# A change to a kernel

A Trainium2 kernel in raw Bass. Each change is traced through the code before it is run; then its result is given, and at the end why.

## The inputs

From the reference program:

~~~python
D_MODEL = 1024
BATCH = 1
SEQ = 512
DEPTH = 2
N_MEM = 256
NORM_EPS = 1e-6
ROPE_THETA = 500000.0
HEAD_DIM = 64
ROT_DIM = HEAD_DIM // 4
BLOCK = 128
LRU_WIDTH = D_MODEL
LRU_HEADS = 4
LRU_HEAD_DIM = LRU_WIDTH // LRU_HEADS
CONV_WIDTH = 4
LRU_C = 8.0
B_HEADS = 8
B_WIDTH = B_HEADS * HEAD_DIM
DILATED_PATTERN = ((128, 1), (512, 4), (2048, 16))
C_HEADS = 16
C_KV_HEADS = 2
C_WINDOW = 128
C_Q_WIDTH = C_HEADS * HEAD_DIM
C_KV_WIDTH = C_KV_HEADS * HEAD_DIM
C_QKV = C_Q_WIDTH + 2 * C_KV_WIDTH
XA_HEADS = 4
XA_HEAD_DIM = 128
XA_WIDTH = XA_HEADS * XA_HEAD_DIM
D_FF = -(-8 * D_MODEL // (3 * 256)) * 256
AB_IN = 2 * LRU_WIDTH + 3 * B_WIDTH
AB_SPLITS = (LRU_WIDTH, 2 * LRU_WIDTH, 2 * LRU_WIDTH + B_WIDTH, 2 * LRU_WIDTH + 2 * B_WIDTH)
AB_OUT = LRU_WIDTH + B_WIDTH
N_EVEN = (DEPTH + 1) // 2
N_ODD = DEPTH // 2
NEG = -1e30
kernel_name = "hybrid_rglru_dilated_swa_sink_block"
~~~

The reference program's inputs, by name, type and shape:

~~~text
x: float32 [1, 512, 1024]
mem: float32 [1, 256, 1024]
mix_norm: float32 [2, 1024]
ab_w_in: float32 [1, 1024, 3584]
lru_conv_w: float32 [1, 4, 1024]
lru_conv_b: float32 [1, 1024]
lru_wa: float32 [1, 4, 256, 256]
lru_ba: float32 [1, 4, 256]
lru_wx: float32 [1, 4, 256, 256]
lru_bx: float32 [1, 4, 256]
lru_lambda: float32 [1, 1024]
ab_w_out: float32 [1, 1536, 1024]
c_w_qkv: float32 [1, 1024, 1280]
c_b_qkv: float32 [1, 1280]
c_sinks: float32 [1, 16]
c_w_out: float32 [1, 1024, 1024]
c_b_out: float32 [1, 1024]
xa_norm: float32 [2, 1024]
xa_mem_norm: float32 [2, 1024]
xa_wq: float32 [2, 1024, 512]
xa_wkv: float32 [2, 1024, 1024]
xa_wo: float32 [2, 512, 1024]
ffn_norm: float32 [2, 1024]
ffn_w_gate_up: float32 [2, 1024, 5632]
ffn_w_down: float32 [2, 2816, 1024]
final_norm: float32 [1024]
~~~

## The kernel

This version passes the check below. Parts that the changes do not touch are left out, as marked.

~~~python
import concourse.bass as bass
from concourse import mybir
from contextlib import ExitStack
F32 = mybir.dt.float32
F32R = mybir.dt.float32r
ALU = mybir.AluOpType
ACT = mybir.ActivationFunctionType
AX = mybir.AxisListType
P = 128
T = 512
D = 1024
DB = D // P
TB = T // P
M = 256
MB = M // P
LRU_HEADS = 4
B_HEADS = 8
C_HEADS = 16
HD = 64
XH = 4
D_FF = 2816
EPS = 1e-6
LRU_C = 8.0
CONV = 4
NEG = -1e30
BANK = 512
SLOTS = 4
CHUNK = (12, 10)
STAGES = [("in_x", 2, 4), ("in_q", 1, 4), ("gates", 4, 1), ("in_k", 1, 4),
          ("in_v", 1, 4), ("mixer", 2, 6), ("out0", 2, 6)]
for _l in (0, 1):
    if _l:
        STAGES += [("qkv_q0", 1, 4), ("qkv_kv", 1, 2), ("window", 2, 4), ("out1", 2, 4)]
    STAGES += [(f"xq{_l}", 1, 4), (f"xattn{_l}", 2, 2), (f"xo{_l}", 2, 2),
               (f"up{_l}0", CHUNK[0] // 2, 4), (f"down{_l}0", 2, CHUNK[0] // 2),
               (f"up{_l}1", CHUNK[1] // 2, 4), (f"down{_l}1", 2, CHUNK[1] // 2)]
GROUP0, UNIT0, GROUPS = {}, {}, {}
_g = _u = 0
for _n, _ng, _nu in STAGES:
    GROUP0[_n], UNIT0[_n], GROUPS[_n] = _g, _u, _ng
    _g += _ng
    _u += _ng * _nu
UNITS = _u
LAST_BY_TOKEN = 3
OUT0_ROWS = (4, 0, 1, 2, 3, 5)
STEPS, Y_UNITS = 12, 8
PAIRS, Q_UNITS = C_HEADS // 2, 4
PACKS = ((0, 1, 2, 8), (3, 4, 5), (6, 7))
PACK0 = 64
SPREAD1 = (PACK0 + 176, PACK0 + 48, 32)
# ... lines 51 to 56 stand in the diff
                                                ("ba", DB), ("bx", DB), ("lam", DB), ("b_qkv", 10), ("b_out", DB),
                                                ("sinks", C_HEADS), ("eps", 1)]:
    COL[_n] = _c
    _c += _w
NCOL = _c
FIRST_TURN = {2: 2, 4: 3, 6: 4, 7: 5}
WARM = 18
QUARTERS = 4
def split_turns(second, end):
    if end - second == 2:
        return {-1: end, 2: end + 1, 3: end + 2, 5: end + 3, 7: end + 4, DB: end + 6}
    return {-1: second + 3, 0: min(second + 4, end + 2), 1: min(second + 5, end + 2), 2: min(second + 6, end + 2),
            3: end + 2, 5: end + 3, 7: end + 4, DB: end + 6}
def xattn_plan():
    return dict(scores=[(i, 0, M, M * i) for i in range(TB)], reduces=[(0, TB, M)], probs=[(M * i, M) for i in range(TB)],
                turns=[(M * i + P * j, BANK * j + P * i) for j in range(MB) for i in range(TB)],
                t_width=MB * BANK, values=[(j, BANK * j, 0, T, j == 0) for j in range(MB)], width=TB * M)
def window_plan():
    chunks = ((0, 1), (2, 3))
    first = [max(i - 1, 0) for i in range(TB)]
    wide = [P * (i - first[i] + 1) for i in range(TB)]
    start = [sum(wide[:i]) for i in range(TB)]
    blocks = [[(i, j, start[i] + P * (j - first[i])) for i in c for j in range(first[i], i + 1)] for c in chunks]
    return dict(chunks=chunks, first=first, wide=wide, start=start, base=[start[c[0]] for c in chunks], blocks=blocks,
                c_wide=[P * len(b) for b in blocks], width=sum(wide))
def mixer_plan():
    chunks = ((0, 1), (2,), (3,))
    start = [P * i * (i + 1) // 2 for i in range(TB)]
    blocks = [[(i, j, start[i] + P * j) for i in c for j in range(i + 1)] for c in chunks]
    return dict(chunks=chunks, start=start, base=[start[c[0]] for c in chunks], blocks=blocks,
                c_wide=[P * len(b) for b in blocks], width=10 * P)
def trunk(nc, x, mem, w_in, w_gates, w_out0, w_qkv, w_out1, xa_wq, xa_wkv, xa_wo, w_gate_up, w_down,
          vectors, gains, mask0, mask1, rope_cos, rope_sin, identity, out):
    ctx = ExitStack()
    with ctx:
        base = 16512
        top = [base]
        def at(name, shape, dt, offset):
            return nc.alloc_sbuf_tensor_at(name, shape, dt, offset=offset)
# ... lines 96 to 105 left out
        z_const = zone(0)
# ... lines 107 to 112 left out
        f_hi = at("f_hi", [P, CHUNK[0], T], F32R, z_fh)
        f_lo = at("f_lo", [P, CHUNK[0], T], F32R, z_fl)
        lru_r = at("lru_r", [P, DB, T], F32, z_fh)
        lru_a = at("lru_a", [P, DB, T], F32, z_fl)
        mem_hi = [at("mem_hi0", [P, DB, M], F32R, z_y), f_hi[:, 8:12, :].rearrange("p a (b n) -> p (a b) n", n=M)]
        mem_lo = [at("mem_lo0", [P, DB, M], F32R, z_y + 8192), f_lo[:, 8:12, :].rearrange("p a (b n) -> p (a b) n", n=M)]
        xc = at("xc", [P, DB, T], F32, z_x)
        q1 = at("q1", [P, DB, T], F32, z_x)
        ff_g = at("ff_g", [P, 2, T], F32, z_y)
        ff_u = at("ff_u", [P, 2, T], F32, z_y + 4096)
        pack = [at(f"pack{i}", [P, T], F32, z_y + 2048 * i) for i in range(2)]
        rope1 = [at(f"rope1_{i}", [P, T], F32, z_y + 4096 + 2048 * i) for i in range(2)]
        mem_x1 = at("mem_x1", [P, DB, M], F32, z_y + 8192)
        mem_x0 = at("mem_x0", [P, DB, M], F32, z_v)
        mem_sq = at("mem_sq", [P, DB, M], F32, z_y + 8192)
        q0 = at("q0", [P, 4, T], F32, z_q)
        qx_hi, qx_lo = at("qx_hi", [P, 4, T], F32R, z_v), at("qx_lo", [P, 4, T], F32R, z_q)
        mk_hi, mk_lo = at("mk_hi", [P, XH, M], F32R, z_k), at("mk_lo", [P, XH, M], F32R, z_mk)
        mv_hi, mv_lo = at("mv_hi", [P, MB, 512], F32R, z_k + 4096), at("mv_lo", [P, MB, 512], F32R, z_mv)
        xpad = [at(f"xpad{i}", [P, T + CONV], F32, z_k + 2080 * i) for i in range(2)]
        k0 = at("k0", [P, 4, T], F32, z_k)
        k1 = at("k1", [P, 2, T], F32, z_k)
        m1 = at("m1", [P, 2 * TB * P], F32, z_k + 4096)
        rope0 = [at(f"rope0_{i}", [P, T], F32, z_fh + 2048 * (8 + i)) for i in range(2)]
        pack0 = [at(f"pack0_{i}", [P, T], F32, o) for i, o in enumerate((z_fh + 2048 * 11, z_fl + 2048 * 8))]
        m0 = at("m0", [P, TB * P], F32, z_fl + 2048 * 11)
        v0 = at("v0", [P, TB, 512], F32, z_v)
        k1_in = at("k1_in", [P, T], F32, z_v)
        v1_t = at("v1_t", [P, T], F32, z_v + 2048)
        v1 = at("v1", [P, TB, P], F32, z_v + 4096)
        mk = at("mk", [P, XH, M], F32, z_mk)
        mv = at("mv", [P, MB, 512], F32, z_mv)
        gate_i = at("gate_i", [P, 2, T], F32, z_mk)
        lru_d = at("lru_d", [P, 4, T], F32, z_mk)
        y_in = at("y_in", [P, 2, T], F32, z_mv)
        gain = at("gain", [P, D], F32, z_x + 8192)
        row_sq = at("row_sq", [P, 2 * TB, BANK], F32, z_zh)
        y_out = at("y_out", [P, TB, D], F32, z_zl)
        sq = at("sq", [P, 2, T], F32, z_const)
# ... lines 152 to 158 stand in the diff
        neg_sinks = at("neg_sinks", [P, C_HEADS], F32, z_small + 32)
        root = at("root", [P, 1], F32, z_small + 4640)
        stat = at("stat", [P, 3, 6, TB], F32, z_small + 256)
        cos_t = at("cos_t", [P, T], F32, z_small + 544)
        sin_t = at("sin_t", [P, T], F32, z_small + 2592)
        rms_tok = at("rms_tok", [P, 2 * TB], F32, z_small + 4672)
# ... lines 165 to 170 stand in the diff
        def bank(group, m):
            return (group % 2) * 4 + m
        def sem(name):
            return ctx.enter_context(nc.semaphore(name))
        def v(name, m=0, n=1):
            return vec[:, COL[name] + m:COL[name] + m + n]
        s_ident, s_vec, s_rope, s_mask = [sem(n) for n in ("s_ident", "s_vec", "s_rope", "s_mask")]
        s_x = [sem(f"s_x_quarter{i}") for i in range(QUARTERS)]
        s_mem = sem("s_mem")
        s_raw = [sem(f"s_raw{i}") for i in range(SLOTS)]
        s_begun = sem("s_weight_begun")
        s_hi = sem("s_weight_hi")
        s_lo = sem("s_weight_lo")
        s_used = sem("s_weight_used")
        s_free = [sem("s_banks_free0"), sem("s_banks_free1")]
        s_done = {n: sem(f"s_done_{n}") for n, _, _ in STAGES if n[:2] not in ("up", "do") and "attn" not in n and n not in ("mixer", "window")}
        s_done |= {n: sem(f"s_done_{n}") for n in ("down00", "down01", "down10")}
        s_ff = sem("s_ff_tiles")
        s_ff_gate, s_ff_silu, s_ff_up = sem("s_ff_gate"), sem("s_ff_silu"), sem("s_ff_up")
        s_ff_prod, s_ff_hi, s_ff_lo = sem("s_ff_prod"), sem("s_ff_hi"), sem("s_ff_lo")
# ... lines 191 to 196 stand in the diff
        s_rms = sem("s_rms")
        s_tok_sum, s_tok_rms, s_tok = sem("s_token_sum"), sem("s_token_rms"), sem("s_token_rstd")
        s_qk = sem("s_qk_scaled")
        s_rstd = sem("s_rstd")
        s_dve, s_act = sem("s_dve_chain"), sem("s_act_chain")
        s_const = sem("s_const")
        s_xp, s_c0, s_xc = sem("s_x_scaled"), sem("s_conv_first"), sem("s_conv")
        s_xch, s_xcl = sem("s_conv_hi"), sem("s_conv_lo")
        s_y_done, s_y, s_yg = sem("s_y_done"), sem("s_y_scaled"), sem("s_gelu")
        s_sp_e, s_sp = sem("s_exp_lambda"), sem("s_softplus")
        s_gate, s_gx = sem("s_gate_i"), sem("s_gated_input")
        s_at, s_lq, s_ls = sem("s_decay"), sem("s_one_minus_a2"), sem("s_input_scale")
        s_rec, s_rech, s_recl = sem("s_rec"), sem("s_rec_hi"), sem("s_rec_lo")
        s_v0 = sem("s_v0")
        s_qkv1, s_qkv1b, s_q1_done = sem("s_qkv1"), sem("s_qkv1_biased"), sem("s_q1_done")
        s_pack, s_spread = [sem(f"s_pack{i}") for i in range(3)], [sem(f"s_spread{i}") for i in range(3)]
        s_rot = sem("s_packs_rotated")
        s_v1p, s_v1 = sem("s_v1_turned"), sem("s_v1")
        s_ms, s_mem_sum = sem("s_mem_rms"), sem("s_mem_sum")
        s_mh, s_ml = sem("s_mem_hi"), sem("s_mem_lo")
        s_xh, s_xl = sem("s_cross_hi"), sem("s_cross_lo")
        s_pth = sem("s_prob_turned_hi")
        s_rows, s_fin_o = [sem("s_rows_left"), sem("s_rows_right")], [sem("s_final_left"), sem("s_final_right")]
        s_gained, s_mean = sem("s_left_gained"), sem("s_left_mean")
        s_out = sem("s_out")
        ATTN = {}
        for name in ("xattn0", "xattn1"):
            a = dict(name=name, heads=XH, **xattn_plan())
            a["bank"] = lambda i, g=GROUP0[name]: (i + 4 * (g % 2)) % 8
            a["o_banks"] = [a["bank"](i) for i in (6, 7)]
            a["prob"] = [at(f"prob_{name}{i}", [P, a["width"]], F32, z_zh + 4 * a["width"] * i) for i in range(3)]
            z_turned = z_zh + 12 * a["width"]
            homes = [z_turned, z_turned + 8 * a["t_width"], z_x]
            a["prob_th"] = [at(f"prob_th_{name}{i}", [P, a["t_width"]], F32R, o) for i, o in enumerate(homes)]
            a["prob_tl"] = [at(f"prob_tl_{name}{i}", [P, a["t_width"]], F32R, o + 4 * a["t_width"]) for i, o in enumerate(homes)]
            assert z_turned + 16 * a["t_width"] <= z_raw
            for s in ("scores", "max", "read", "exp", "rden", "prob", "turned", "pt", "head", "o_hi", "o_lo",
                      "filler", "filled"):
# ... lines 235 to 242 left out
        mx["prob"] = [at(f"prob_mixer{n}", [P, mx["width"]], F32, o)
                      for n, o in enumerate(early + early[:2] + [z_zh + 4 * wide, z_zh + 5 * wide])]
        early = [z_fl + wide, z_fl + 2 * wide]
        mx["prob_t"] = [at(f"prob_t_mixer{n}", [P, mx["width"]], F32, o)
                        for n, o in enumerate(early + early + [z_zh + wide * i for i in range(4)])]
# ... lines 248 to 269 left out
        wn["prob"] = [at(f"prob_window{n}", [P, wn["width"]], F32, o) for n, o in enumerate(homes)]
# ... lines 271 to 293 left out
        def _(sp):
# ... lines 295 to 331 left out
            def keys_rest():
                sp.wait_ge(s_qkv1b, 5)
                for e, r in enumerate((slice(0, HD - ROT), slice(HD + ROT, P))):
                    for half, to in enumerate((slice(0, HD - ROT), slice(HD + ROT, P))):
# ... lines 336 to 404 left out
        def _(pool):
            def normalise(a, n):
                pool.wait_ge(a["s_rden"], n + 1)
                for i, (c, w) in enumerate(a["probs"]):
# ... lines 409 to 489 left out
        def _(pe):
# ... lines 491 to 497 left out
            def group(g_static, g, u0_static, u0, units, rhs, done, n=T, before=None, hook=None, first=0, last=None,
                      attention_told=False, only=False, hook_at=None):
                for j in range(first, units if last is None else last):
# ... lines 501 to 507 left out
                    half = (u0_static + j) % SLOTS
                    for x_, (m, kk) in enumerate(order):
                        k = 2 * j + kk
                        if before and m == 0:
                            before(k)
                        if hook and (j, x_) == (hook_at or (min(2, units - 1), 4)):
                            hook()
                        hi, lo = rhs(k)
                        ins = product(ps[:, bank(g_static, m), 0:n], half, kk, P * m, P * (m + 1), hi, lo,
                                      k == 0, k == 2 * units - 1, x_ == 0 and not (attention_told and j == 0))
                        if j == units - 1 and kk == 1:
                            ins.then_inc(done, 1)
            def stage(name, units, rhs, done, ready=None, norm=None, first=0):
                g0, u0, ng = GROUP0[name], UNIT0[name], GROUPS[name]
                hook = (lambda: (memory_sum if norm == "mem" else norm_sum)(norm, g0 + 1)) if norm else None
                group(g0, g0, u0, u0, units, rhs, done, before=ready, hook=hook, first=first, only=ng == 1,
                      hook_at={"mix0": (3, 2), "mem": (3, 4)}.get(norm))
                if norm == "mem":
                    pe.wait_ge(s_ms, 7)
                elif norm and ng > 1:
                    pe.wait_ge(s_rms, NORM[norm] + 1)
                if norm == "mix0":
                    pe.wait_ge(s_tok_rms, 1)
                rest, at_g, at_u = ng - 1, g0 + 1, u0 + units
                def body(i):
                    for s in range(2):
                        group(at_g + s, at_g + s + 2 * i, at_u + units * s, at_u + units * s + 2 * units * i,
                              units, rhs, done)
                if 2 * units % SLOTS == 0:
                    if rest // 2:
                        loop(pe, rest // 2, body)
                    if rest % 2:
                        group(at_g + rest - 1, at_g + rest - 1, at_u + units * (rest - 1),
                              at_u + units * (rest - 1), units, rhs, done)
                else:
                    for s in range(rest):
                        group(at_g + s, at_g + s, at_u + units * s, at_u + units * s, units, rhs, done)
            def ahead(name, units, rhs, done, ready, told=True):
                g0, u0 = GROUP0[name], UNIT0[name]
# ... lines 547 to 553 stand in the diff
                    for t in range(TB):
                        ins = pe.matmul(ps[:, bank(g, 2), t:t + 1], acc[:, t * P:(t + 1) * P], ones[:, 0:1],
                                        start=True, stop=True)
                    ins.then_inc(s_tok_sum, 1)
                if norm[:2] == "xa":
                    for t in range(TB):
# ... lines 560 to 565 stand in the diff
                pe.wait_ge(s_ms, 5)
                pe.wait_ge(s_free[g % 2], free_needed(g))
                pe.matmul(ps[:, bank(g, 2), 0:M], ones[:], mem_rstd[:], start=True, stop=True)
                for t in range(MB):
                    ins = pe.matmul(ps[:, bank(g, 3), t:t + 1], mem_rstd[:, t * P:(t + 1) * P], ones[:, 0:1],
                                    start=True, stop=True)
                ins.then_inc(s_mem_sum, 1)
            def z(k):
                return z_hi[:, k, :], z_lo[:, k, :]
            def f(k):
                return f_hi[:, k, :], f_lo[:, k, :]
            def z_ready(norm):
                return lambda k: pe.wait_ge(s_zl, NORM[norm] * DB + k + 1)
            def attention(a, l, fill, next_unit):
                g = GROUP0[a["name"]]
                pe.wait_ge(s_free[g % 2], free_needed(g))
                def scores(n):
                    if n == 0:
                        pe.wait_ge(s_xl, 8 * l + 2)
                    pe.wait_ge(s_xl, 8 * l + 2 + n + 1)
                    if n >= 2:
                        pe.wait_ge(a["s_read"], n - 1)
                    b0 = BANK * (a["bank"](0) + 2 * (n % 2))
                    for i, k0_, nk, c in a["scores"]:
                        o = flat[:, b0 + c:b0 + c + nk]
                        qh, ql = qx_hi[:, n, i * P:(i + 1) * P], qx_lo[:, n, i * P:(i + 1) * P]
                        kh, kl = mk_hi[:, n, k0_:k0_ + nk], mk_lo[:, n, k0_:k0_ + nk]
                        ins = pe.matmul(o, qh, kh, start=True, stop=False)
                        if n == 0 and i == 0:
                            ins.then_inc(s_used, 1)
                        pe.matmul(o, qh, kl, start=False, stop=False)
                        ins = pe.matmul(o, ql, kh, start=False, stop=True)
                    ins.then_inc(a["s_scores"], 1)
                def turns(n):
                    pe.wait_ge(a["s_prob"], n + 1)
                    if n >= 1:
                        pe.wait_ge(a["s_pt"], 2 * n)
                    t0 = a["bank"](4) * BANK
# ... lines 604 to 675 left out
            pe.wait_ge(s_const, 1)
            def warm(count):
                for _ in range(count):
                    pe.matmul(ps[:, 3, 0:P], ones[:], ones[:], start=True, stop=True)
            warm(WARM)
            stage("in_x", 4, z, s_done["in_x"], ready=z_ready("mix0"), norm="mix0")
            stage("in_q", 4, z, s_done["in_q"], norm="mem")
# ... lines 683 to 687 left out
            def values_by_token():
                g, u0 = GROUP0["in_v"], UNIT0["in_v"]
                pe.wait_ge(s_free[g % 2], free_needed(g))
                for j in range(4):
                    pe.wait_ge(s_lo, u0 + j + 1)
                    slot = (u0 + j) % SLOTS
                    for t in range(TB):
                        o = ps[:, bank(g, t), :]
# ... lines 696 to 722 left out
            def mixer_turns(p, e, c):
# ... lines 724 to 732 left out
                for x_, (i, j, src) in enumerate(mx["blocks"][c]):
# ... lines 734 to 736 left out
            def mixer_values(p):
# ... lines 738 to 742 left out
                for x_, (i, j, src) in enumerate(blocks):
# ... lines 744 to 788 left out
            for l in (0, 1):
                if l:
                    stage("qkv_q0", 4, z, s_done["qkv_q0"], ready=z_ready("mix1"), norm="mix1")
                    pe.wait_ge(s_rms, NORM["mix1"] + 1)
                    g, u0 = GROUP0["qkv_kv"], UNIT0["qkv_kv"]
                    pe.wait_ge(s_free[g % 2], free_needed(g))
                    for j in range(2):
                        pe.wait_ge(s_lo, u0 + j + 1)
                        half = (u0 + j) % SLOTS
                        for m in range(2):
                            for q_ in range(4):
                                k = 4 * j + q_
                                c0 = 256 * (q_ // 2) + P * m
                                ins = product(ps[:, bank(g, m), :], half, q_ % 2, c0, c0 + P, *z(k), k == 0, k == DB - 1,
# ... lines 803 to 821 left out
                    def window_turns(p, e, c):
# ... lines 823 to 830 left out
                        for x_, (i, j, src) in enumerate(wn["blocks"][c]):
# ... lines 832 to 834 left out
                    def window_values(p):
# ... lines 836 to 840 left out
                        for x_, (i, j, src) in enumerate(blocks):
# ... lines 842 to 939 left out
                stage(f"xq{l}", 4, z, s_done[f"xq{l}"], ready=z_ready(f"xa{l}"), norm=f"xa{l}")
# ... lines 941 to 944 left out
                for c in range(2):
                    stage(f"up{l}{c}", 4, z, s_ff, ready=z_ready(f"ffn{l}") if c == 0 else None,
                          norm=f"ffn{l}" if c == 0 else None)
# ... lines 948 to 952 left out
            def turn_residual(half):
                pe.wait_ge(s_free[(last_g + half) % 2], free_needed(last_g + half))
                for t in range(TB):
                    for m in range(4):
                        pe.matmul(ps[:, bank(last_g + half, t), P * m:P * (m + 1)], h[:, 4 * half + m, P * t:P * (t + 1)],
                                  ident[:], start=m == 0, stop=False, is_transpose=True, skip_group_check=True)
            def rows_of_unit(half, j, t):
                u = last_u + last_units * half + j
                o = ps[:, bank(last_g + half, t), :]
# ... lines 962 to 987 left out
        def _(dve):
# ... lines 989 to 991 left out
            def low_part(u, u_static):
                slot = u_static % SLOTS
                dve.wait_ge(s_hi, u + 1)
                dve.tensor_tensor(w_lo[:, slot], raw[:, slot], w_hi[:, slot].bitcast(F32), ALU.subtract).then_inc(s_lo, 1)
            def low_to(u1):
                for u in range(told[0], min(u1, UNITS)):
                    low_part(u, u)
                told[0] = max(told[0], min(u1, UNITS))
            def residual(norm, done, bias=None, group0=0, norm_next=True, units=()):
                turn = split_turns(*units) if done else {}
                def low(m):
                    dve.wait_ge(s_zh, NORM[norm] * DB + m + 1)
                    dve.scalar_tensor_tensor(z_lo[:, m, :], h[:, m, :], v(f"g_{norm}", m), z_hi[:, m, :].bitcast(F32),
                                             ALU.mult, ALU.subtract).then_inc(s_zl, 1)
                    dve.wait_ge(s_sq, NORM[norm] * DB + m + 1)
                    if m == 0:
                        ins = dve.tensor_copy(acc[:], sq[:, 0, :])
                    else:
                        ins = dve.tensor_tensor(acc[:], acc[:], sq[:, m % 2, :], ALU.add)
                    if m == DB - 1:
                        ins.then_inc(s_acc, 1)
                    else:
                        link(ins)
                if done:
                    low_to(turn[-1])
                for m in range(DB if done else 0):
                    dve.wait_ge(done, m + 1)
                    b = bank(group0 + m // 4, m % 4)
                    if bias:
                        ins = dve.scalar_tensor_tensor(h[:, m, :], ps[:, b, :], v(bias, m), h[:, m, :], ALU.add, ALU.add)
                    else:
                        ins = dve.tensor_tensor(h[:, m, :], ps[:, b, :], h[:, m, :], ALU.add)
                    link(ins)
                    dve.nop().then_inc(s_free[b // 4], 1)
                    if norm_next:
                        dve.nop().then_inc(s_h, 1)
                        if m:
                            low(m - 1)
                    low_to(turn.get(m, 0))
                if norm_next:
                    for m in range(DB - 1 if done else 0, DB):
# ... lines 1033 to 1038 stand in the diff
                dve.wait_ge(s_rms, NORM[norm] + 1)
                if norm[:2] == "xa":
                    link(dve.reciprocal(rms_q[:, TB:], rms_q[:, TB:]))
                    dve.tensor_scalar(rms_q[:, 0:TB], rms_q[:, TB:], P ** -0.5, None, ALU.mult).then_inc(s_rstd, 1)
                else:
                    dve.reciprocal(rstd[:], sq[:, 0, :]).then_inc(s_rstd, 1)
                dve.wait_ge(s_rstd, NORM[norm] + 1)
            def scaled(dst, g, m, done, count, free=1):
                dve.wait_ge(done, count)
                b = bank(g, m)
                link(dve.tensor_tensor(dst, ps[:, b, :], rstd[:], ALU.mult))
                dve.nop().then_inc(s_free[b // 4], free)
            def rotate(rows, tmp, tiles):
                r = slice(0, 32 * tiles)
                swap = list(range(8, 16)) + list(range(8)) + list(range(24, 32)) + list(range(16, 24))
                link(dve.stream_shuffle(tmp[0][r, :], rows[r, :], swap))
                dve.tensor_tensor(tmp[1][r, :], rows[r, :], cos_t[r, :], ALU.mult)
                link(dve.tensor_tensor(tmp[0][r, :], tmp[0][r, :], sin_t[r, :], ALU.mult))
                dve.tensor_tensor(rows[r, :], tmp[1][r, :], tmp[0][r, :], ALU.add).then_inc(s_rot, 1)
            def memory_squares():
                dve.wait_ge(s_ms, 4)
                for n in (4, 2):
                    link(dve.tensor_tensor(mem_sq[:, 0:n, :], mem_sq[:, 0:n, :], mem_sq[:, n:2 * n, :], ALU.add))
                dve.tensor_tensor(mem_rstd[:], mem_sq[:, 0, :], mem_sq[:, 1, :], ALU.add).then_inc(s_ms, 1)
            def memory_one_over_rms():
                dve.wait_ge(s_ms, 7)
                link(dve.reciprocal(mem_rstd[:], mem_rstd[:]))
                link(dve.reciprocal(small[:, 0:2], small[:, 2:4]))
            def memory_low(l, tiles=range(DB)):
                for m in tiles:
                    dve.wait_ge(s_mh, DB * l + m + 1)
                    dve.scalar_tensor_tensor(mem_lo[l][:, m, :], (mem_x0, mem_x1)[l][:, m, :], v(f"g_mem{l}", m),
                                             mem_hi[l][:, m, :].bitcast(F32), ALU.mult, ALU.subtract).then_inc(s_ml, 1)
            def keys_scaled(a):
                for n in range(XH):
                    dve.wait_ge(a["s_filler"], n // 2 + 1)
                    dve.tensor_tensor(mk[:, n, :], ps[:, a["k_banks"][n // 2], (n % 2) * M:(n % 2 + 1) * M], mem_rstd[:],
                                      ALU.mult).then_inc(a["s_filled"], 1)
            def keys_low(l):
                for b in range(2):
                    dve.wait_ge(s_xh, 8 * l + b + 1)
                    dve.tensor_tensor(mk_lo[:, 2 * b:2 * b + 2, :], mk[:, 2 * b:2 * b + 2, :],
                                      mk_hi[:, 2 * b:2 * b + 2, :].bitcast(F32), ALU.subtract).then_inc(s_xl, 1)
            def values_low(a, l, t):
                dve.wait_ge(s_xh, 8 * l + 6 + t + 1)
                dve.scalar_tensor_tensor(mv_lo[:, t, :], ps[:, a["o_banks"][t], :], small[:, t:t + 1],
                                         mv_hi[:, t, :].bitcast(F32), ALU.mult, ALU.subtract).then_inc(s_xl, 1)
            def query_low(l, t):
                g = GROUP0[f"xq{l}"]
                dve.wait_ge(s_xh, 8 * l + 2 + t + 1)
                dve.tensor_tensor(qx_lo[:, t, :], ps[:, bank(g, t), :], qx_hi[:, t, :].bitcast(F32), ALU.subtract).then_inc(s_xl, 1)
            def output(a, tile, k):
                dve.wait_ge(a["s_o_hi"], tile + 1)
                dve.tensor_tensor(f_lo[:, k, :], ps[:, a["o_banks"][tile % 2], :], f_hi[:, k, :].bitcast(F32),
                                  ALU.subtract).then_inc(a["s_o_lo"], 1)
            def attention(a, l):
                u0 = UNIT0[a["name"]]
                def maxima(n):
                    st = stat[:, n % 3]
                    dve.wait_ge(a["s_scores"], n + 1)
                    s0 = BANK * (a["bank"](0) + 2 * (n % 2))
# ... lines 1100 to 1105 left out
                    dve.wait_ge(a["s_exp"], n + 1)
                    dve.reciprocal(st[:, 4, 0:TB], st[:, 2, 0:TB]).then_inc(a["s_rden"], 1)
                def turned(n):
                    if n >= 3:
                        dve.wait_ge(a["s_head"], n - 2)
                    for half in range(2):
                        dve.wait_ge(s_pth, 2 * XH * l + 2 * n + half + 1)
                        c, t0 = slice(BANK * half, BANK * (half + 1)), (a["bank"](4) + half) * BANK
                        dve.tensor_tensor(a["prob_tl"][n % 3][:, c], flat[:, t0:t0 + BANK],
                                          a["prob_th"][n % 3][:, c].bitcast(F32), ALU.subtract).then_inc(a["s_pt"], 1)
                keys_low(l)
                for t in range(4):
                    query_low(l, t)
                dve.wait_ge(s_xl, 8 * l + 6)
                dve.nop().then_inc(s_free[GROUP0[f"xq{l}"] % 2], 4)
                maxima(0)
                maxima(1)
                low_to(u0 + 3)
                denominator(0)
                denominator(1)
                maxima(2)
                low_to(u0 + 4)
                maxima(3)
                turned(0)
                denominator(2)
                low_to(u0 + 5)
                turned(1)
                denominator(3)
                values_low(a, l, 0)
                values_low(a, l, 1)
                turned(2)
                output(a, 0, 0)
                low_to(u0 + 6)
                output(a, 1, 1)
                turned(3)
                low_to(u0 + 7)
                output(a, 2, 2)
                low_to(u0 + 8)
# ... lines 1144 to 1150 stand in the diff
            lam, S = v("lam", 0, DB), [small[:, 8 * i:8 * i + 8] for i in range(8)]
            link(dve.scalar_tensor_tensor(S[1], lam, -1.0, lam, ALU.mult, ALU.max))
            link(dve.tensor_scalar(S[1], S[1], -1.0, None, ALU.mult))
            dve.nop().then_inc(s_sp_e, 1)
            low_to(1)
            residual("mix0", None)
            memory_squares()
            one_over_rms("mix0")
            dve.wait_ge(s_tok_rms, 1)
            dve.reciprocal(rms_tok[:, TB:], rms_tok[:, 0:TB]).then_inc(s_tok, 1)
            def conv(m):
                dve.wait_ge(s_c0, m + 1)
                for tap in range(1, CONV):
                    ins = dve.scalar_tensor_tensor(xc[:, m, :], xpad[m % 2][:, tap:tap + T],
                                                   v("conv_w", tap * DB + m), xc[:, m, :], ALU.mult, ALU.add)
                    if tap < CONV - 1:
                        link(ins)
                ins.then_inc(s_xc, 1)
            def conv_low(m):
                dve.wait_ge(s_xch, m + 1)
                dve.tensor_tensor(f_lo[:, m, :], xc[:, m, :], f_hi[:, m, :].bitcast(F32), ALU.subtract).then_inc(s_xcl, 1)
            for m0_ in (0, 4):
                for i in range(6):
                    m = m0_ + i
                    if i < 4:
                        if m >= 2:
                            dve.wait_ge(s_xc, m - 1)
                        scaled(xpad[m % 2][:, CONV - 1:CONV - 1 + T], GROUP0["in_x"] + m // 4, m % 4, s_done["in_x"], m + 1)
                        dve.nop().then_inc(s_xp, 1)
                    if 1 <= i <= 4:
                        conv(m - 1)
                    if i >= 2:
                        conv_low(m - 2)
                    low_to(UNIT0["in_x"] + m0_ + {0: 7, 2: 8, 4: 9, 5: 10}.get(i, 0))
            def qk_scaled(x_, name):
                for t in range(4):
                    scaled(x_[:, t, :], GROUP0[name], t, s_done[name], t + 1)
                    dve.nop().then_inc(s_qk, 1)
# ... lines 1189 to 1235 left out
            def rec_low(m):
                dve.wait_ge(s_rech, m + 1)
                dve.tensor_tensor(f_lo[:, m, :], xc[:, m, :], f_hi[:, m, :].bitcast(F32), ALU.subtract).then_inc(s_recl, 1)
# ... lines 1239 to 1316 left out
            for l in (0, 1):
                if l:
                    one_over_rms("mix1")
# ... lines 1320 to 1449 left out
                for c in range(2):
# ... lines 1451 to 1454 left out
                    def ff_group(i, s, g_static):
# ... lines 1456 to 1473 left out
                        for p in range(2):
                            tile = bass.ds(4 * i + (2 * s + p), 1)
                            dve.wait_ge(s_ff_hi, 2 * n + p + 1)
                            dve.tensor_tensor(f_lo[:, tile, :], ff_u[:, p:p + 1, :], f_hi[:, tile, :].bitcast(F32),
                                              ALU.subtract).then_inc(s_ff_lo, 1)
# ... lines 1479 to 1485 left out
                    loop(dve, groups // 2, body)
                    if groups % 2:
                        ff_group(groups // 2, 0, g0)
                    down0 = UNIT0[f"down{l}{c}"]
                    told[0] = down0 + 6
                    if (l, c) != (1, 1):
                        residual("mix1", s_done[f"down{l}{c}"], group0=GROUP0[f"down{l}{c}"], norm_next=c == 1,
                                 units=(down0 + CHUNK[c] // 2, down0 + CHUNK[c]))
            last_g, last_u = GROUP0["down11"], UNIT0["down11"]
            low_to(last_u + 7)
            dve.wait_ge(s_vec, 32)
            for t in range(TB):
                dve.wait_ge(s_sq, len(NORMS) * DB + t + 1)
                dve.tensor_tensor(y_out[:, t, 0:BANK], ps[:, bank(last_g, t), :], gain[:, 0:BANK], ALU.mult).then_inc(s_gained, 1)
            low_to(last_u + 8)
            dve.tensor_scalar(small[:, 8:12], small[:, 0:4], 1.0 / D, EPS, ALU.mult, ALU.add).then_inc(s_mean, 1)
            low_to(last_u + 10)
            for t in range(TB):
                dve.wait_ge(s_rms, len(NORMS) + t + 1)
                dve.reciprocal(small[:, 16 + t:17 + t], small[:, 12 + t:13 + t]).then_inc(s_rstd, 1)
                dve.wait_ge(s_rstd, len(NORMS) + t + 1)
                dve.scalar_tensor_tensor(y_out[:, t, BANK:], ps[:, bank(last_g + 1, t), :], small[:, 16 + t:17 + t],
                                         gain[:, BANK:], ALU.mult, ALU.mult).then_inc(s_fin_o[1], 1)
        @block.scalar
        def _(act):
            def residual(norm):
                def high(dst, m):
                    act.activation(dst[:, m, :], h[:, m, :], ACT.Identity, scale=v(f"g_{norm}", m)).then_inc(s_zh, 1)
                if norm != "mix0":
                    act.activation(root[:], v("eps"), ACT.Sqrt)
                for m in range(DB):
                    if norm == "mix0":
                        act.wait_ge(s_x[m // 2], 16)
                    else:
                        act.wait_ge(s_h, (NORM[norm] - 1) * DB + m + 1)
                    high(z_hi, m)
                    if m >= 2:
                        act.wait_ge(s_zl, NORM[norm] * DB + m)
# ... lines 1524 to 1529 stand in the diff
                    act.activation(rms_tok[:, 0:TB], ps[:, bank(GROUP0["in_x"] + 1, 2), 0:TB], ACT.Sqrt, bias=v("eps"),
                                   scale=1.0 / D).then_inc(s_tok_rms, 1)
                if norm[:2] == "xa":
                    act.activation(rms_q[:, TB:], ps[:, rms_bank[norm], 0:TB], ACT.Sqrt, bias=v("eps"),
                                   scale=1.0 / D).then_inc(s_rms, 1)
                    return
                act.activation(sq[:, 0, :], ps[:, rms_bank[norm], :], ACT.Sqrt, bias=v("eps"),
                               scale=1.0 / D).then_inc(s_rms, 1)
            rms_bank = {"mix0": bank(GROUP0["in_x"] + 1, 3), "mix1": bank(GROUP0["qkv_q0"] + 1, 3)}
            for l in (0, 1):
                rms_bank[f"xa{l}"] = bank(GROUP0[f"xq{l}"] + 1, 3)
                rms_bank[f"ffn{l}"] = bank(GROUP0[f"up{l}0"] + 1, 3)
            def memory_squares():
                act.wait_ge(s_mem, 16)
                for b in range(4):
                    act.activation(mem_sq[:, 2 * b:2 * b + 2, :].rearrange("p a n -> p (a n)"),
                                   mem_x0[:, 2 * b:2 * b + 2, :].rearrange("p a n -> p (a n)"), ACT.Square).then_inc(s_ms, 1)
            def memory_root():
                act.wait_ge(s_mem_sum, 1)
                b = bank(GROUP0["gates"], 2)
                act.activation(mem_rstd[:], ps[:, b, 0:M], ACT.Sqrt, bias=v("eps"), scale=1.0 / D).then_inc(s_ms, 1)
                act.activation(small[:, 2:4], ps[:, b + 1, 0:MB], ACT.Sqrt, bias=v("eps"), scale=1.0 / D).then_inc(s_ms, 1)
            def memory_high(l):
                act.wait_ge(s_mem, 16 * (l + 1))
                for m in range(DB):
                    act.activation(mem_hi[l][:, m, :], (mem_x0, mem_x1)[l][:, m, :], ACT.Identity,
                                   scale=v(f"g_mem{l}", m)).then_inc(s_mh, 1)
            def output(a, tile, k):
                act.wait_ge(a["s_head"], tile + 1)
                act.activation(f_hi[:, k, :], ps[:, a["o_banks"][tile % 2], :], ACT.Copy).then_inc(a["s_o_hi"], 1)
            def attention(a, l):
                def exps(n):
                    st = stat[:, n % 3]
                    act.wait_ge(a["s_max"], n + 1)
                    if n >= 3:
                        act.wait_ge(a["s_turned"], n - 2)
                    s0 = BANK * (a["bank"](0) + 2 * (n % 2))
                    for i, (c, w) in enumerate(a["probs"]):
                        ins = act.activation(a["prob"][n % 3][:, c:c + w], flat[:, s0 + c:s0 + c + w], ACT.Exp,
# ... lines 1569 to 1572 left out
                def turned(n):
# ... lines 1574 to 1576 left out
                    for half in range(2):
                        t0 = (a["bank"](4) + half) * BANK
                        act.activation(a["prob_th"][n % 3][:, BANK * half:BANK * (half + 1)], flat[:, t0:t0 + BANK],
                                       ACT.Copy).then_inc(s_pth, 1)
                def values_high(t):
                    act.wait_ge(a["s_filler"], t + 1)
                    act.activation(mv_hi[:, t, :], ps[:, a["o_banks"][t], :], ACT.Copy, scale=small[:, t:t + 1]).then_inc(s_xh, 1)
                act.activation(root[:], v("eps"), ACT.Exp)
                act.wait_ge((mx, wn)[l]["s_filled"], XH)
                for b in range(2):
                    act.activation(mk_hi[:, 2 * b:2 * b + 2, :].rearrange("p a n -> p (a n)"),
                                   mk[:, 2 * b:2 * b + 2, :].rearrange("p a n -> p (a n)"), ACT.Copy).then_inc(s_xh, 1)
                name, g = f"xq{l}", GROUP0[f"xq{l}"]
                for t in range(4):
                    act.wait_ge(s_done[name], t + 1)
                    act.activation(qx_hi[:, t, :], ps[:, bank(g, t), :], ACT.Copy).then_inc(s_xh, 1)
# ... lines 1593 to 1609 left out
            act.wait_ge(s_const, 1)
            act.activation(root[:], ones[:, 0:1], ACT.Sqrt)
# ... lines 1612 to 1614 left out
            for m0_ in (0, 4):
                for i in range(5):
# ... lines 1617 to 1621 left out
                    if i >= 1:
                        act.wait_ge(s_xc, m)
                        act.activation(f_hi[:, m - 1, :], xc[:, m - 1, :], ACT.Copy).then_inc(s_xch, 1)
# ... lines 1625 to 1636 left out
            for hd in range(LRU_HEADS):
                g = GROUP0["gates"] + hd
                act.wait_ge(s_done["gates"], 4 * (hd + 1))
                for p in range(2):
                    m = 2 * hd + p
                    act.activation(lru_r[:, m, :], ps[:, bank(g, p), :], ACT.Sigmoid, bias=v("ba", m)).then_inc(s_act, 1)
                    if m >= 2:
                        act.wait_ge(s_gx, m - 1)
                    act.activation(gate_i[:, p, :], ps[:, bank(g, 2 + p), :], ACT.Sigmoid, bias=v("bx", m)).then_inc(s_gate, 1)
# ... lines 1646 to 1663 left out
            for t in range(TB):
                act.wait_ge(s_done["in_v"], t + 1)
                act.activation(v0[:, t, :], ps[:, bank(g_v, t), :], ACT.Copy,
# ... lines 1667 to 1672 left out
            def rec_high(m):
                act.wait_ge(s_rec, m + 1)
                act.activation(f_hi[:, m, :], xc[:, m, :], ACT.Copy).then_inc(s_rech, 1)
# ... lines 1676 to 1684 left out
            def mixer_copied(p, e, c):
# ... lines 1686 to 1692 left out
                act.activation(mx["prob_t"][n][:, c0:c0 + w], ps[:, mx["t_banks"][(3 * n + c) % 2], 0:w],
                               ACT.Copy).then_inc(mx["s_pt_act"], 1)
# ... lines 1695 to 1710 left out
            for l in (0, 1):
                if l:
# ... lines 1713 to 1742 left out
                    def window_copied(p, e):
# ... lines 1744 to 1748 left out
                        act.activation(wn["prob_t"][n][:, c0:c0 + w], ps[:, wn["t_banks"][1], 0:w],
                                       ACT.Copy).then_inc(wn["s_pt_act"], 1)
# ... lines 1751 to 1766 left out
                    act.activation(v1[:, :, :].rearrange("p a n -> p (a n)"), ps[:, wn["t_banks"][0], :],
                                   ACT.Copy).then_inc(s_v1, 1)
# ... lines 1769 to 1817 left out
                for c in range(2):
                    n0 = (D_FF // P * l + sum(CHUNK[:c])) // 2
                    def ff_group(i, s):
# ... lines 1821 to 1824 left out
                        for p in range(2):
                            act.wait_ge(s_ff_prod, 2 * n + p + 1)
                            act.activation(f_hi[:, bass.ds(4 * i + (2 * s + p), 1), :], ff_u[:, p:p + 1, :],
                                           ACT.Copy).then_inc(s_ff_hi, 1)
# ... lines 1829 to 1835 left out
                if l == 0:
                    residual("mix1")
            last_g = GROUP0["down11"]
            def row_squares(half, t):
                act.wait_ge(s_rows[half], t + 1)
                n = TB * half + t
                act.activation(row_sq[:, n, :], ps[:, bank(last_g + half, t), :], ACT.Square,
# ... lines 1843 to 1847 left out
            for t in range(TB):
# ... lines 1849 to 1854 left out
                act.activation(y_out[:, t, 0:BANK], y_out[:, t, 0:BANK], ACT.Copy,
# ... lines 1856 to 1909 left out
~~~

## The check

Each version is built for the chip and then run in the instruction-level simulator with its race detector on. The run must end, and the outputs must be finite and agree with the reference within bounds. A version can fail by a data race, a semaphore race, a deadlock, NaN or inf, wrong values, a read of memory that it has not written, or a refusal by the build. The simulator fills memory that was never written with NaN and refuses most reads of bytes that still belong to an earlier tile.

## Change 1, to the kernel above

~~~diff
--- before.py
+++ after.py
@@ -51,6 +51,7 @@
 ROT = HD // 4
 NORMS = ("mix0", "xa0", "ffn0", "mix1", "xa1", "ffn1")
 NORM = {n: i for i, n in enumerate(NORMS)}
+SPLIT = {n: i for i, n in enumerate(("ffn0", "mix1", "ffn1"))}
 COL = {}
 _c = 0
 for _n, _w in [(f"g_{n}", DB) for n in NORMS] + [("g_mem0", DB), ("g_mem1", DB), ("conv_w", CONV * DB), ("conv_b", DB),
@@ -152,7 +153,8 @@
         acc = at("acc", [P, T], F32, z_const + 4096)
         rstd = at("rstd", [P, T], F32, z_const + 6144)
         ident = at("ident", [P, P], F32, z_const + 8192)
-        ones = at("ones", [P, P], F32, z_const + 8704)
+        ones_r = at("ones_r", [P, P], F32R, z_const + 8704)
+        ones = ones_r[:].bitcast(F32)
         vec = at("vec", [P, NCOL], F32, z_const + 9216)
         z_small = z_const + 9216 + (4 * NCOL + 31) // 32 * 32
         small = at("small", [P, 8 * 8], F32, z_small)
@@ -165,6 +167,7 @@
         stat0 = at("stat0", [P, 3, 5, 2 * TB], F32, z_small + 4704)
         mem_rstd = at("mem_rstd", [P, M], F32, z_small + 5184)
         rms_q = at("rms_q", [P, 2 * TB], F32, z_small + 6208)
+        acc_hi, acc_lo = at("acc_hi", [P, T], F32R, z_const + 6144), at("acc_lo", [P, T], F32R, z_const + 4096)
         assert z_small + 6240 <= nc.sbuf_usable_end, (z_small + 6240, nc.sbuf_usable_end)
         ps = ctx.enter_context(nc.psum_tensor("ps", [P, 8, BANK], F32))
         flat = ps[:, :, :].rearrange("p b n -> p (b n)")
@@ -191,6 +194,7 @@
         s_h = sem("s_h")
         s_sq = sem("s_sq")
         s_acc = sem("s_acc")
+        s_ach, s_acl = sem("s_acc_hi"), sem("s_acc_lo")
         s_zh = sem("s_z_hi")
         s_zl = sem("s_z_lo")
         s_sum = sem("s_sum")
@@ -547,7 +551,10 @@
                 return lambda j: group(g0, g0, u0, u0, units, rhs, done, before=ready, first=j, last=j + 1,
                                        attention_told=told)
             def norm_sum(norm, g):
-                pe.wait_ge(s_acc, NORM[norm] + 1)
+                if norm in SPLIT:
+                    pe.wait_ge(s_acl, SPLIT[norm] + 1)
+                else:
+                    pe.wait_ge(s_acc, NORM[norm] + 1)
                 if g >= 2:
                     pe.wait_ge(s_free[g % 2], free_needed(g))
                 if norm == "mix0":
@@ -560,6 +567,10 @@
                         ins = pe.matmul(ps[:, bank(g, 3), t:t + 1], acc[:, t * P:(t + 1) * P], ones[:, 0:1],
                                         start=True, stop=True)
                     ins.then_inc(s_sum, 1)
+                    return
+                if norm in SPLIT:
+                    pe.matmul(ps[:, bank(g, 3), :], ones_r[:], acc_hi[:], start=True, stop=False)
+                    pe.matmul(ps[:, bank(g, 3), :], ones_r[:], acc_lo[:], start=False, stop=True).then_inc(s_sum, 1)
                     return
                 pe.matmul(ps[:, bank(g, 3), :], ones[:], acc[:], start=True, stop=True).then_inc(s_sum, 1)
             def memory_sum(norm, g):
@@ -1033,6 +1044,9 @@
                         low(m)
                         if not done:
                             low_to(FIRST_TURN.get(m, 0))
+                if norm_next and norm in SPLIT:
+                    dve.wait_ge(s_ach, SPLIT[norm] + 1)
+                    dve.tensor_tensor(acc_lo[:], acc[:], acc_hi[:].bitcast(F32), ALU.subtract).then_inc(s_acl, 1)
                 if done:
                     low_to(turn[DB])
             def one_over_rms(norm):
@@ -1144,7 +1158,7 @@
                 output(a, 3, 3)
                 dve.wait_ge(a["s_o_lo"], XH)
                 dve.nop().then_inc(s_free[(GROUP0[a["name"]] + 1) % 2], 4)
-            dve.memset(ones[:], 1.0).then_inc(s_const, 1)
+            dve.memset(ones, 1.0).then_inc(s_const, 1)
             for b in range(2):
                 link(dve.memset(xpad[b][:, 0:CONV - 1], 0.0))
             dve.wait_ge(s_vec, 16)
@@ -1524,6 +1538,9 @@
                     act.activation(sq[:, m % 2, :], h[:, m, :], ACT.Square).then_inc(s_sq, 1)
                 if norm == "mix0":
                     memory_squares()
+                if norm in SPLIT:
+                    act.wait_ge(s_acc, NORM[norm] + 1)
+                    act.activation(acc_hi[:], acc[:], ACT.Copy).then_inc(s_ach, 1)
                 act.wait_ge(s_sum, NORM[norm] + 1)
                 if norm == "mix0":
                     act.wait_ge(s_tok_sum, 1)
~~~

### Trace

1. The diff, in order.
   - `SPLIT` gives ffn0, mix1, ffn1 the indices 0, 1, 2.
   - `ones` becomes an F32 view of the new F32R tensor `ones_r` at z_const+8704. Address and shape are unchanged.
   - `acc_hi` (F32R, [128,512]) is placed at z_const+6144, the address of `rstd`. `acc_lo` is placed at z_const+4096, the address of `acc`.
   - Semaphores `s_ach` and `s_acl` are added.
   - `norm_sum` on PE waits on `s_acl` for the three split norms. It runs two F32R matmuls into `bank(g, 3)` and increments `s_sum` once.
   - DVE `residual` adds a wait on `s_ach` and the subtraction into `acc_lo`.
   - The memset takes `ones`.
   - ACT `residual` adds a wait on `s_acc` and a Copy into `acc_hi`.

2. Addresses. `sq` is 2·512·4 = 4096 bytes from z_const, `acc` covers 4096 to 6144, `rstd` 6144 to 8192, and `ident` starts at 8192. Each new tensor is 2048 bytes, so `acc_hi` covers exactly `rstd` and `acc_lo` exactly `acc`. `ones_r` is 512 bytes and ends at 9216, where `vec` starts. No space is added.

3. Counts of `s_acc`. DVE increments it once per norm at `m == DB - 1`. ACT waits for `NORM[norm] + 1`, which is 3 for ffn0, 4 for mix1 and 6 for ffn1. The norms mix0, xa0 and xa1 also increment it, so the values are reached in order. No later increment can come early, since DVE reaches the next norm only after `one_over_rms` has waited on `s_rms`.

4. Counts of `s_ach` and `s_acl`. ACT increments `s_ach` once per split norm. DVE waits for 1, 2, 3 and increments `s_acl`; PE waits for 1, 2, 3. Could DVE add a spurious increment? The printed calls `residual("mix1", ..., norm_next=c == 1, ...)` run for (0,0), (0,1) and (1,0). The guard `norm_next and norm in SPLIT` is true only for (0,1), and ACT calls `residual("mix1")` only at `l == 0`. One each. The calls for ffn0 and ffn1 are in left-out lines; their norms need the `s_acc` and `s_zl` increments that only `norm_next` gives, so they take the same branch.

5. Is there a cycle? ACT issues all eight Squares of the norm, then waits on `s_acc`. DVE's last add needs `s_sq` and `s_zh`, both already issued by ACT. DVE then waits on `s_ach`, whose Copy needs only `s_acc`. PE waits on `s_acl`. ACT's next wait, on `s_sum`, follows the Copy in its queue, so the chain is straight.

6. Does the DVE wait hold back weight parts that PE needs before the hook? The hook comes at `(min(2, units - 1), 4)`, in unit 2, so PE needs three units. For mix1, units (down0+5, down0+10), `split_turns(second, end)` gives `7: end + 4`. That is told before the new wait, while `low_to(turn[DB])` (end+6) comes after it. Four units suffice. For ffn the bounds are in left-out lines, but a final spread gives 7 as `end + 4` in both branches of `split_turns`.

7. `acc` overwritten in place. The ACT Copy reads `acc` after `s_acc`, a completion increment on the last add. The DVE subtraction waits for `s_ach`, raised when that Copy completes, so the write to `acc_lo` cannot pass ACT's read. The same wait covers DVE's own read after write of `acc`, because `s_ach` implies `s_acc`. The Trainium skill's Vector page warns that the drain does not protect such a read; here a semaphore chain does. In and out patterns are identical element for element, and a `tensor_tensor` has no 2-port mode, so the halves are not reordered.

8. Next write of `acc`. After ffn0 it is `dve.tensor_copy(acc[:], sq[:, 0, :])` of mix1. Before it DVE ran `one_over_rms`, waiting on `s_rms`; ACT raised that after `s_sum`, carried by PE's second matmul. The TensorE page states that matmuls start and complete in program order, so the increment on the second covers both reads. The same holds for mix1 to xa1. After ffn1 no norm of `NORMS` follows.

9. `acc_hi` over `rstd`: does ACT overwrite live reciprocals? Before ffn0, mix0's `rstd` was read on DVE by `scaled` for the in_* stages and last by `y_tile` in the mixer stage, and xa0 writes only `rms_q`. Before mix1, readers are the feed-forward groups, before the down residual. Before ffn1, readers are the qkv stages of mix1 and `q_tile` in the window stage. In `scaled` each read is wrapped in `link`, and DVE's queue is strict FIFO. The `s_acc` increment sits on a later DVE instruction, so ACT's write follows. The lines of `ff_group` that use `rstd` are left out; their results must reach `f_hi` and the down matmuls whose `done` the residual awaits, which puts them before too.

10. New `rstd` over `acc_hi`. `dve.reciprocal(rstd[:], sq[:, 0, :])` follows `s_rms`, which follows `s_sum`, which follows both reads of `acc_hi`. ACT's write of `sq[:, 0, :]` by Sqrt also comes after `s_sum`, hence after `acc` consumed both `sq` slots.

11. PSUM. `bank(g, 3)` gets start=True, stop=False, then start=False, stop=True over the same 512 columns: one bank, one group. The interrupted weight group lives in the banks of `g0`, the other parity, so its bits are untouched. The existing wait on `s_free` and the stage's wait on `s_rms` still bracket the bank; `rms_bank` names it unchanged.

12. Values. The product was ones·acc in F32. Now acc = hi + lo, hi is rounded by the F32R output of the Copy, and lo is the remainder, rounded again. 1.0 is exact in the narrower form, so the sum keeps nearly full precision.

13. Is each operand legal? Both operands of each new matmul are F32R, 128×128 and 128×512, the dtype pairing the kernel's hi/lo tensors are made for. DVE writes F32R elsewhere (`w_lo`, `f_lo`), and ACT Copy writes F32R elsewhere (`f_hi`). `ones[:]` and `ones[:, 0:1]` now index an access pattern, which slices alike. One open question: `ones_r` is filled through an F32 view and read as F32R. The Trainium skill does not say that an F32R operand must come from an F32R write. The bytes are written by `dve.memset(ones, 1.0)` before `s_const`, and PE waits `pe.wait_ge(s_const, 1)` first. No read precedes the write.

14. Weighing. No printed line yields a cycle, a stale read or a miscount. The riskiest new access is ACT writing `acc_hi` over `rstd`, closed by `act.wait_ge(s_acc, NORM[norm] + 1)` together with DVE's order. The in-place `acc_lo` is closed by `dve.wait_ge(s_ach, ...)`. The remaining doubt is a build check on the F32 memset feeding an F32R matmul. The forecast is that the version should pass.

Verdict before the run: it passes the check (chance of passing: 76 in 100).

### Result

The version passed the check. It also gave the right result on a Trainium2 chip.

## Why change 1 passed

A near version deadlocked:

~~~text
DeadlockException: Deadlock detected!
simulate(): machine quiescent with 44 timeline(s) still parked — deadlock:
  core 0 I-10271: parked on SemWait { wait: SyncWait { sync_type: semaphore, id: 136, ant_name: Some("s_ff_gate"), wait_mode: sem_ge_reg, wait_value: None, wait_reg: Some("Activation_tmp_10268") }, receive_overhead_ns: 8 }
  core 0 I-10966: parked on SemWait { wait: SyncWait { sync_type: semaphore, id: 116, ant_name: Some("s_weight_used"), wait_mode: sem_ge_reg, wait_value: None, wait_reg: Some("SP_tmp_464") }, receive_overhead_ns: 0 }
[cut]
~~~

From that version to this one:

~~~diff
--- before.py
+++ after.py
@@ -1045,5 +1045,5 @@
                         if not done:
                             low_to(FIRST_TURN.get(m, 0))
-                if norm in SPLIT:
+                if norm_next and norm in SPLIT:
                     dve.wait_ge(s_ach, SPLIT[norm] + 1)
                     dve.tensor_tensor(acc_lo[:], acc[:], acc_hi[:].bitcast(F32), ALU.subtract).then_inc(s_acl, 1)
~~~

The sequence holds because each `s_ach` wait on DVE has a matching ACT Copy that does not depend on DVE's later work. The place most easily broken is the call of `residual("mix1", ..., norm_next=c == 1, ...)` for (l, c) = (0, 0), which only adds the down result into `h`. The line `if norm_next and norm in SPLIT:` skips the split there.

The near version has only `if norm in SPLIT:`. At (0, 0) DVE then waits for `s_ach` to reach `SPLIT["mix1"] + 1` = 2, while only the ffn0 Copy has raised it, to 1. ACT issues the second Copy in `residual("mix1")` under `if l == 0`, after its feed-forward groups of both chunks. Those groups of chunk 1 need `s_ff_gate` from DVE, whose queue stands at the wait.

The message fits: an Activation wait is parked on `s_ff_gate`, and SP on `s_weight_used`, likely because PE lacks further weight low parts from DVE. The parked DVE wait on `s_ach` is not in the printed part of the message; the code gives it. The rule comes from the code: engines take their instructions in order, so a wait must not stand before work that its own increment depends on.

The trace in hindsight. The forecast was right. Step 4 decided it: "The guard `norm_next and norm in SPLIT` is true only for (0,1)", against one ACT call at `l == 0`. It asked only about a spurious increment and did not follow what an unguarded wait at (0, 0) would do, which is how the near version stopped.

Steps 4, 6 and 9 rested partly on left-out lines: the calls for ffn0 and ffn1, their unit bounds, and the readers of `rstd` in `ff_group`, `y_tile` and `q_tile`. The pass settles those for the simulator. Step 13's doubt, an F32 memset feeding an F32R operand, is settled for the build by the pass and for the chip by its own right result.

To carry over. When a cross-engine wait is added to a helper that is called with a flag turning part of it off, list every call and check that the other engine makes the matching increment before it needs anything that follows the wait.
